# A change to a kernel

A Trainium2 kernel in raw Bass. Each change is traced through the code before it is run; then its result is given, and at the end why.

## The inputs

From the reference program:

~~~python
D_MODEL = 2048
BATCH = 1
SEQ = 512
DEPTH = 1
MEM_LEN = 256
EPS = 1e-6
HG_HEADS = 6
HG_DK = 128
HG_DV = 128
HG_WIDTH = HG_HEADS * HG_DK
HG_CHUNK = 64
DIL_GROUPS = ((128, 1), (512, 4), (2048, 16))
DIL_HEADS_PER_GROUP = 4
DIL_HEADS = DIL_HEADS_PER_GROUP * len(DIL_GROUPS)
DIL_HEAD_DIM = 64
DIL_WIDTH = DIL_HEADS * DIL_HEAD_DIM
DIL_QBLOCK = 128
ALIBI_MAX = 8.0
MEM_HEADS = 4
MEM_HEAD_DIM = 128
MEM_WIDTH = MEM_HEADS * MEM_HEAD_DIM
N_BRANCH = 3
MIX_WIDTH = HG_WIDTH + DIL_WIDTH + MEM_WIDTH
N_IN = 5 * HG_WIDTH + 3 * DIL_WIDTH + MEM_WIDTH + N_BRANCH * D_MODEL
PEER_HEADS = 8
PEER_NKEYS = 128
PEER_N_EXPERTS = PEER_NKEYS * PEER_NKEYS
PEER_HALF = 128
PEER_QDIM = 2 * PEER_HALF
PEER_TOPK = 16
PEER_TBLOCK = 64
kernel_name = "hybrid_hgrn2_dilated_mem_peer_encoder"
_drawn_inputs = setup_inputs
def setup_inputs(seed: int = 0) -> dict:
    key = jax.random.key(seed)
    ks = jax.random.split(key, 20)
    f32 = jnp.float32
    def nrm(k, shape, scale):
        return jax.random.normal(k, shape, f32) * scale
    D = D_MODEL
    return {
        "x": nrm(ks[0], (BATCH, SEQ, D), 1.0),
        "mem": nrm(ks[1], (BATCH, MEM_LEN, D), 1.0),
        "g_mix": 1.0 + nrm(ks[2], (DEPTH, D), 0.02),
        "w_in": nrm(ks[3], (DEPTH, D, N_IN), D ** -0.5),
        "b_gate": nrm(ks[4], (DEPTH, N_BRANCH * D), 0.02),
        "lb_fwd_logits": nrm(ks[5], (DEPTH + 1, HG_WIDTH), 0.1),
        "lb_bwd_logits": nrm(ks[6], (DEPTH + 1, HG_WIDTH), 0.1),
        "g_hgrn": 1.0 + nrm(ks[7], (DEPTH, HG_DV), 0.02),
        "w_mem_kv": nrm(ks[8], (DEPTH, D, 2 * MEM_WIDTH), D ** -0.5),
        "g_mem": 1.0 + nrm(ks[9], (DEPTH, D), 0.02),
        "w_up": nrm(ks[10], (DEPTH, MIX_WIDTH, D), MIX_WIDTH ** -0.5),
        "w_out": nrm(ks[11], (DEPTH, D, D), D ** -0.5),
        "g_ffn": 1.0 + nrm(ks[12], (DEPTH, D), 0.02),
        "w_peer_q": nrm(ks[13], (DEPTH, D, PEER_HEADS * PEER_QDIM), D ** -0.5),
        "peer_sub_keys": nrm(ks[14], (DEPTH, 2, PEER_NKEYS, PEER_HALF), PEER_HALF ** -0.5),
        "peer_u": nrm(ks[15], (DEPTH, PEER_N_EXPERTS, D), D ** -0.5),
        "peer_v": nrm(ks[16], (DEPTH, PEER_N_EXPERTS, D), 0.5),
        "g_final": 1.0 + nrm(ks[17], (D,), 0.02),
    }
def setup_inputs(seed=0):
    import zlib
    import numpy as np
    out = dict(_drawn_inputs(seed))
    spreads = {}
    factors = {'b_gate': 5.08, 'g_hgrn': 14.327, 'g_mem': 7.655, 'g_final': 7.988, 'g_ffn': 3.147}
    for name, (base, spread) in spreads.items():
        noise = np.random.default_rng([zlib.crc32(name.encode()), seed]).standard_normal(out[name].shape)
        drawn = base * np.exp(spread * noise) if base else spread * noise
        out[name] = __import__('jax').numpy.asarray(drawn.astype(out[name].dtype))
    for name, factor in factors.items():
        out[name] = (out[name] * factor).astype(out[name].dtype)
    return out
~~~

## The kernel

This version passes the check below. Parts that the changes do not touch are left out, as marked.

~~~python
from contextlib import ExitStack
import concourse.bass as bass
from concourse import mybir
ALU = mybir.AluOpType
ACT = mybir.ActivationFunctionType
F32 = mybir.dt.float32
F32R = mybir.dt.float32r
U32 = mybir.dt.uint32
I32 = mybir.dt.int32
AX_X = mybir.AxisListType.X
P = 128
D = 2048
KT = D // P
T = 512
TT = T // P
# ... lines 16 to 18 left out
HG = 6
DIL_G = 3
DIL_S = 2
MH = 4
PH = 8
TOPK = 16
# ... lines 25 to 28 left out
DMW = T + 3 * P
NEG = -3.0e38
N_KV = 2 * MH
# ... lines 32 to 41 stand in the diff
C_MG = C_MQ + N_MQ
C_D = C_MG + N_MEM_GATES
C_H = C_D + DIL_S * N_D
C_UP = C_H + HG * N_H
# ... lines 46 to 60 left out
DILATIONS = (1, 4, 16)
REACH = 64
C_ID, C_ONE, C_DM = 0, P, 2 * P
C_SCAN = C_DM + 3 * DMW
C_IOTA = C_SCAN + TT * (P + 1)
C_IO16 = C_IOTA + P
C_SL = C_IO16 + TOPK
NCONST = C_SL + 12
# ... lines 69 to 75 left out
    def __init__(self, sem, names, base=0):
        self.sem, self.names, self.n = sem, list(names), len(names)
# ... lines 78 to 80 left out
    def done(self, instruction, name):
        assert self.names[self.next % self.n] == name, (self.names[self.next % self.n], name)
        self.next += 1
        instruction.then_inc(self.sem, 1)
    def at(self, name, it=0):
        return it * self.n + (self.base + self.where[name])
    def wait(self, eng, name, it=0):
        eng.wait_ge(self.sem, self.at(name, it))
    def wait_iterations(self, eng, it):
        eng.wait_ge(self.sem, it * self.n + self.base)
def norm_names(r):
    act = ["sqrt"] + [f"hi{k}" for k in range(KT)]
    xn, lo = [f"xn{k}" for k in range(KT)], [f"lo{k}" for k in range(KT)]
# ... lines 94 to 99 left out
def mem_names():
    u = [(h, tt) for h in range(MH) for tt in range(TT)]
    pe = [f"vt{h}" for h in range(MH)] + [f"sc{h}{tt}" for h, tt in u[:2]]
    for k, (h, tt) in enumerate(u):
# ... lines 104 to 107 left out
    def steps(names, k):
        return [f"{s}{u[k][0]}{u[k][1]}" for s in names] if k < len(u) else []
    dve += steps(("mx", "nm"), 0) + steps(("mx", "nm"), 1) + steps(("rc", "sp"), 0)
    for k, (h, tt) in enumerate(u):
# ... lines 112 to 121 left out
    return at
GATHERS = gathers_at()
# ... lines 124 to 155 stand in the diff
    for l in range(7):
        if l < 6:
# ... lines 158 to 175 left out
def encoder_block_kernel(nc, x_t, mem_t, const, level_mask, params, sub_keys_t,
                         w_kv, w_in, w_up, w_out, w_pq, w_u, w_v, out_t):
    ctx = ExitStack()
    with ctx:
        def sb(name, shape, dt=F32):
            return ctx.enter_context(nc.sbuf_tensor(name, shape, dt))
        def sem(name):
            return ctx.enter_context(nc.semaphore(name))
# ... lines 184 to 203 left out
        cst = sb("constants", [P, NCONST])
# ... lines 205 to 207 left out
        small = sb("small", [P, 160])
        WA = 15400
        arena = sb("arena", [P, WA])
        ident = cst[:, C_ID:C_ID + P]
        ones = cst[:, C_ONE:C_ONE + P]
        dist = cst[:, C_DM:C_DM + 3 * DMW].rearrange("p (g w) -> p g w", g=3)
        scan_ones = cst[:, C_SCAN:C_SCAN + TT * (P + 1)]
        iota = cst[:, C_IOTA:C_IOTA + P]
        iota16 = cst[:, C_IO16:C_IO16 + TOPK]
        psum = ctx.enter_context(nc.psum_tensor("banks", [P, 8, T], F32))
        bank = [psum[:, b] for b in range(8)]
        y_sparse = psum[:, 4:8].rearrange("p a b -> p (a b)")
        acc = bank[0:2]
# ... lines 221 to 224 left out
        acc_free = sem("acc_free")
        consts_in = sem("consts_in")
        masks_in = sem("masks_in")
        mem_in = [sem(f"mem_in{b}") for b in range(2)]
        x_in = [sem(f"x_in{b}") for b in range(2)]
# ... lines 230 to 235 stand in the diff
        hg_out = sem("hg_out")
        mix_in = [sem(f"mix_in{b}") for b in range(2)]
# ... lines 238 to 280 left out
        odd_low = {r: Steps(sem(f"norm_pool{r}"), [f"lo{k}" for k in range(1, KT, 2)]) for r in (0, 2)}
        mp, md, ma = (Steps(sem(f"mem_{e}"), n) for e, n in zip(("pe", "dve", "act"), mem_names()))
        dp, dd, da = (Steps(sem(f"dil_{e}"), n, b) for e, n, b in zip(("pe", "dve", "act"), dil_names(), (0, 1, 0)))
        hp, hd, ha = (Steps(sem(f"hg_{e}"), n, b) for e, n, b in zip(("pe", "dve", "act"), hg_names(), (0, 1, 0)))
# ... lines 285 to 290 stand in the diff
            return nsq if r else nsq_mem
        def carve(at, *shape):
            n = 1
            for k in shape:
# ... lines 295 to 326 left out
        om = a(2, T)
        m_end = a.at
# ... lines 329 to 335 stand in the diff
        gst = carve(WA - 2 * T, 2, T)
        qkv = carve(WA - 2 * T - 9 * T, 3, 3, T)
# ... lines 338 to 342 left out
        hgt = a(T)
        hsg = a(T)
# ... lines 345 to 405 left out
        dsl = small[:, 8:14]
        dmx, dnm, ddd, ded, dsum = ([small[:, 80 + 32 * u + 4 * k:83 + 32 * u + 4 * k] for u in range(2)]
                                    for k in range(5))
        dzs, dw = (small[:, 16 + 4 * k:19 + 4 * k] for k in range(2))
# ... lines 410 to 492 left out
        def _(act):
            A = nc.scalar
# ... lines 495 to 499 left out
            def ahead(n, i, per, part):
                m = 2 * n + 4 + part
                round_half(i * (per // 2) + m // 4, m % 4)
            def chunk_ready(n, i, per):
                act.wait_ge(half_done, i * (2 * per) + (2 * n + 2))
# ... lines 505 to 510 left out
            act.dma_start(cst[:, C_DM:NCONST], const[:, C_DM:NCONST]).then_inc(masks_in, 16)
            act.dma_start(lmask[:], level_mask).then_inc(masks_in, 16)
            act.sem_inc(acc_free, 2)
# ... lines 514 to 518 left out
            def square_tile(r, src, k):
# ... lines 520 to 523 left out
                A.activation(ring[:, k % n], src[:, k], ACT.Square).then_inc(squared[r], 1)
# ... lines 525 to 545 left out
            A.activation(lbs[:, 24:48], lbs[:, 0:24], ACT.Exp).then_inc(lb_act, 1)
            act.wait_ge(summed[0], KT)
            norm[0][1].wait(act, f"lo{KT - 2}")
            odd_low[0].wait(act, f"lo{KT - 1}")
            for c in range(N_KV):
# ... lines 551 to 554 left out
                A.activation(kvm[:, c], acc[c % 2][:, 0:MEM], ACT.Copy).then_inc(acc_free, 1)
# ... lines 556 to 564 left out
            norm[1][1].wait(act, f"lo{KT - 1}")
            with act.Fori(0, N_MQ // 2) as i:
                for u in range(2):
                    ahead(C_MQ + u, i, 2, 0)
                    chunk_ready(C_MQ + u, i, 2)
                    A.activation(qm[:, 2 * i + u], acc[u][:], ACT.Copy).then_inc(acc_free, 1)
                    ahead(C_MQ + u, i, 2, 1)
            def gate_chunk_out(n, i, per, b, waited):
                act.wait_ge(gate_out[b], waited + 16)
                A.activation(gst[:, b], acc[n % 2][:], ACT.Copy).then_inc(acc_free, 1)
            def gate_store(n, i, per, b, tile):
                act.wait_ge(acc_free, i * per + (n + 3))
                act.dma_start(gate_dram[tile], gst[:, b]).then_inc(gate_out[b], 16)
            for h in range(MH):
                for tt in range(TT):
                    u = (h * TT + tt) % 2
                    md.wait(act, f"nm{h}{tt}")
# ... lines 582 to 584 left out
                    if k % 2 and k // 2 < 2 * N_MEM_GATES:
# ... lines 586 to 588 left out
                        if x % 2:
                            g = x // 2
                            chunk_ready(n, 0, 2)
                            gate_chunk_out(n, 0, 2, g % 2, 16 * (g // 2))
                            gate_store(n, 0, 2, g % 2, g)
                if h:
                    md.wait(act, f"ov{h - 1}")
# ... lines 596 to 611 stand in the diff
                    da.done(A.activation(ded[u], ddd[u], ACT.Exp), f"ed{q}")
                    for g in range(3):
                        lo, hi = (P * v for v in key_tiles(g, TRIPLES[q][0]))
                        da.done(A.activation(pd[:, u, g, lo:hi], pd[:, u, g, lo:hi], ACT.Exp, bias=dnm[u][:, g:g + 1],
                                             accum_out=dsum[u][:, g:g + 1]), f"ex{q}{g}")
# ... lines 617 to 679 stand in the diff
                        te = ht.rearrange("p a b -> p (a b)").rearrange("p (m c) -> p m c", c=blk)
                        ee = he.rearrange("p a b -> p (a b)").rearrange("p (m c) -> p m c", c=blk)
# ... lines 682 to 695 left out
                    if x == 12:
                        hp.wait(act, "o", i)
                        hd.wait(act, "sb0", i)
                        if last:
                            act.wait_ge(hg_out, 16 * (HG - 1) + 16)
                            act.dma_start(late[:, 0:HT - 1], mix_dram[HT:KT - 1].rearrange("k p t -> p k t"))\
                                .then_inc(mix_in[1], 16)
                        ha.done(A.activation(hosq, bank[6][:], ACT.Square), "sq")
                        sqrt_table()
                    if final:
                        for k in range(2):
# ... lines 707 to 715 stand in the diff
                    hd.wait(act, "o2", i)
                    act.dma_start(mix_dram[HG + MH + i], hres).then_inc(hg_out, 16)
            def mix_high(k):
                if k in (0, HT):
                    act.wait_ge(mix_in[k // HT], 32 if k == 0 else 16)
# ... lines 721 to 733 stand in the diff
            def merge_tile(u, i, last):
                if not last:
# ... lines 736 to 740 left out
                for b in range(3):
                    A.activation(gt[:, u, b], gt[:, u, b], ACT.Sigmoid, bias=bgc[:, u, b:b + 1]).then_inc(gates_made, 1)
# ... lines 743 to 751 left out
            for k in range(KT):
# ... lines 753 to 755 left out
                A.activation(xhi[:, k], merged[:, k], ACT.Copy).then_inc(merged_hi, 1)
                if k == 1:
                    ahead(C_UP + 1, E2, 2, 1)
            def out_tile(u, i, last):
# ... lines 760 to 767 left out
                A.activation(nsq[:, u], y[:, 2 * i + u], ACT.Square).then_inc(squared[2], 1)
# ... lines 769 to 778 left out
            norm[2][1].wait(act, f"lo{KT - 2}")
            odd_low[2].wait(act, f"lo{KT - 1}")
# ... lines 781 to 784 left out
            def query_chunk(u, i):
                chunk_ready(C_PQ + u, i, 2)
                A.activation(qpt[:, u], acc[u][:], ACT.Copy).then_inc(acc2_free, 1)
# ... lines 788 to 800 left out
            def expert_chunk(c, i, per, beside=None, after=None, staging=eg):
# ... lines 802 to 809 left out
                act.wait_ge(gelu_out[u], i * (8 * per) + 16 * (c // 2) + 16)
                A.activation(staging[:, u], acc[n % 2][:], ACT.Gelu).then_inc(acc2_free, 1)
                ahead(n, i, per, 1)
                act.wait_ge(acc2_free, i * per + (2 * PH + c + 3))
                act.dma_start(act_dram[i * per + c], staging[:, u]).then_inc(gelu_out[u], 16)
# ... lines 815 to 826 left out
            first = U_1 + U_2 + U_3
# ... lines 828 to 905 left out
        def _(dve):
# ... lines 907 to 928 left out
            sm = lbs[:, 60:72].rearrange("p (d h) -> p d h", d=2)
# ... lines 930 to 942 left out
            def norm_rest(r, src, width, gcol, his=None, lows=None):
# ... lines 944 to 955 left out
                def lo(k):
                    na_.wait(dve, f"hi{k}")
# ... lines 958 to 983 left out
            for h in range(MH):
                mp.wait(dve, f"vt{h}")
                md.done(V.tensor_copy(vm[:, :, h, :], bank[4 + h % 2][:, 0:MEM].rearrange("p (a b) -> p a b", a=MT)),
                        f"vm{h}")
            def save_output(h):
                if h >= 2:
                    dve.wait_ge(mem_out[h % 2], 16)
                mp.wait(dve, f"pv{h}{TT - 1}")
                md.done(V.tensor_copy(om[:, h % 2], bank[6 + h % 2][:]), f"ov{h}")
            units = [(h, tt) for h in range(MH) for tt in range(TT)]
            def mem_maximum(k):
                if k < len(units):
                    n, u = "%d%d" % units[k], k % 2
                    mp.wait(dve, f"sc{n}")
                    md.done(V.reduce_max(mxs[:, u:u + 1], bank[2 + u][:, 0:MEM], AX_X), f"mx{n}")
                    md.wait(dve, f"mx{n}")
                    md.done(V.tensor_scalar(mxs[:, 2 + u:3 + u], mxs[:, u:u + 1], -float(P) ** -0.5, None, ALU.mult),
                            f"nm{n}")
            def mem_weights(k):
                if k < len(units):
# ... lines 1004 to 1006 left out
                    md.wait(dve, f"rc{n}")
# ... lines 1008 to 1011 left out
            for k, (h, tt) in enumerate(units):
                mem_weights(k + 1)
                mp.wait(dve, f"pt{h}{tt}")
# ... lines 1015 to 1019 left out
            save_output(MH - 1)
            dve.wait_ge(masks_in, 32)
            V.memset(vp, 0.0).then_inc(pads_zero, 1)
            dve.wait_ge(pads_zero, 1)
# ... lines 1024 to 1047 stand in the diff
                    dd.wait(dve, f"mx{q}2", i)
                    dd.done(V.tensor_scalar(dnm[u], dmx[u], -1.0, None, ALU.mult), f"nm{q}")
                    dd.done(V.reduce_max(dmm, dmx[u], AX_X), f"mm{q}")
                    dd.wait(dve, f"mm{q}", i)
                    dd.done(V.tensor_scalar(ddd[u], dmx[u], dmm, None, ALU.subtract), f"dd{q}")
                def weights(q):
                    u = q % 2
                    da.wait(dve, f"ex{q}2", i)
                    dd.done(V.tensor_tensor(dzs, ded[u], dsum[u], ALU.mult), f"zs{q}")
                    dd.wait(dve, f"zs{q}", i)
                    dd.done(V.reduce_sum(dz, dzs, AX_X), f"z{q}")
                    dd.wait(dve, f"z{q}", i)
# ... lines 1060 to 1097 stand in the diff
                for d in range(2):
                    hd.wait(dve, f"f{d}", i)
                    hd.done(V.tensor_scalar(hk[:, d], hf[:, d], -1.0, 1.0, ALU.mult, ALU.add), f"k{d}")
                hd.wait(dve, "k1", i)
                hd.done(V.tensor_tensor(hksum, hk[:, 0], hk[:, 1], ALU.add), "ks")
                hp.wait(dve, "vt", i)
# ... lines 1104 to 1189 left out
                hd.wait(dve, "o1", i)
                hd.done(V.tensor_tensor(hres, hres, hsg, ALU.mult), "o2")
# ... lines 1192 to 1200 stand in the diff
            bg_v = prm[:, P_BG:P_BG + N_GATE].rearrange("p (b j) -> p b j", b=3)
            def merged_low(k):
                dve.wait_ge(merged_hi, k + 1)
                V.tensor_tensor(xlo[:, k], merged[:, k], xhi[:, k], ALU.subtract).then_inc(merged_lo, 1)
# ... lines 1205 to 1234 left out
            with dve.Fori(0, KT // 2) as i:
                for u in range(2):
# ... lines 1237 to 1239 left out
                    V.tensor_tensor(y[:, 2 * i + u], xres[:, u], acc[u][:], ALU.add).then_inc(out_read, 1)
                    dve.wait_ge(squared[2], 2 * i + (u + 1))
                    dve.wait_ge(summed[2], 2 * i + (u + 1))
                    V.tensor_tensor(nrm, nrm, nsq[:, u], ALU.add).then_inc(summed[2], 1)
# ... lines 1244 to 1288 left out
                tk.done(V.tensor_scalar(phi, pos, 4, None, ALU.logical_shift_right), "hi")
                tk.done(V.tensor_scalar(plo, pos, 15, None, ALU.bitwise_and), "lo")
# ... lines 1291 to 1329 left out
            with dve.Fori(0, NTB // 2) as i:
                def save_gates(q):
# ... lines 1332 to 1335 left out
                    for x in range(2):
                        pair = bank[2 + x][:].rearrange("p (t h j) -> p t h j", t=2, h=2)
# ... lines 1338 to 1413 left out
        def _(pe):
            M = nc.tensor
            def pe_loop(first, end):
                return nc.Fori(first, end, engines=bass.OrderedEngineSet([mybir.EngineType.PE]), hint_back_edge=True)
# ... lines 1418 to 1428 left out
            def chunk_half(n, i, per, x, width=T, halves=1, **operands):
                s = (2 * n + x) % 4
                ins = half(i * (2 * per) + (2 * n + x), s, acc[n % 2][:, 0:width], list(range(8)), 8 * x, x == 0,
                           x == 1, **operands)
                if halves:
                    ins.then_inc(half_done, halves)
# ... lines 1435 to 1437 left out
            def take_acc(n, i, per):
                pe.wait_ge(acc_free, i * per + (n + 1))
            def take_acc2(n, i, per):
                pe.wait_ge(acc2_free, i * per + (n - C_PQ + 1))
            def column_sum(r, width, steps):
                pe.wait_ge(summed[r], steps)
# ... lines 1444 to 1454 left out
            def tiles_split(r):
                return lambda k: (odd_low[r] if r in odd_low and k % 2 else norm[r][1]).wait(pe, f"lo{k}")
# ... lines 1457 to 1476 left out
            pe.wait_ge(acc_free, C_MG + 2)
            for h in range(MH):
                if h >= 2:
                    md.wait(pe, f"vm{h - 2}")
# ... lines 1481 to 1490 left out
            def mem_output(k):
                h, tt = units[k]
                md.wait(pe, f"ev{h}{tt}")
                if tt == 0 and h >= 2:
                    md.wait(pe, f"ov{h - 2}")
# ... lines 1496 to 1501 left out
            for k, (h, tt) in enumerate(units):
# ... lines 1503 to 1508 left out
                md.wait(pe, f"sp{h}{tt}")
                if k < 2:
                    md.wait(pe, f"vm{MH - 1}")
                for m in range(MT):
                    ins = M.transpose(bank[4 + u][:, P * m:P * m + P], pm[:, u, P * m:P * m + P], ident)
                mp.done(ins, f"pt{h}{tt}")
                if k:
                    mem_output(k - 1)
# ... lines 1517 to 1585 stand in the diff
                            ins = M.transpose(bank[2][:, P * tt:P * tt + P], hv[:, P * tt:P * tt + P], ident)
                        hp.done(ins, "vt")
# ... lines 1588 to 1610 left out
                    if x == 12:
                        hd.wait(pe, "sb0", i)
                        for tt in range(TT):
# ... lines 1614 to 1617 left out
                            if tt < TT - 1:
                                M.matmul(o, hst[:, 1, tt], hqs[:, 1, cols], start=(tt == 0), stop=False)
                            ins = M.matmul(o, hvn[:, tt], ham[:, tt], start=False, stop=True)
                        hp.done(ins, "o")
# ... lines 1622 to 1627 stand in the diff
                m = 4 * i + (2 * C_UP + 2 * u + x)
                if x == 0:
                    up.wait(pe, "m3", 2 * i + (u - 2))
                    half(m, 2 * u, bk[1], range(HG), 0, True, True, ready=ready)
# ... lines 1632 to 1652 left out
            def scores_of(u, i):
                pe.wait_ge(acc2_free, 2 * i + (u + 3))
                if u or not isinstance(i, int):
                    pe.wait_ge(score_saved, 2 * i + u)
                for tt in range(TT):
                    ins = M.matmul(bank[2 + u][:, P * tt:P * tt + P], qpt[:, u, P * tt:P * tt + P], skt[:, u],
                                   start=True, stop=True)
                ins.then_inc(score_done, 1)
# ... lines 1661 to 1693 left out
            first = U_1 + U_2 + U_3
# ... lines 1695 to 1710 left out
            def sub_block_products(s, par):
                first = isinstance(s, int) and s == 0
# ... lines 1713 to 1735 left out
def _constants():
# ... lines 1737 to 1740 left out
    gap = np.arange(DMW)[None, :] - 3 * P - np.arange(P)[:, None]
# ... lines 1742 to 1808 left out
~~~

## The check

Each version is built for the chip and then run in the instruction-level simulator with its race detector on. The run must end, and the outputs must be finite and agree with the reference within bounds. A version can fail by a data race, a semaphore race, a deadlock, NaN or inf, wrong values, a read of memory that it has not written, or a refusal by the build. The simulator fills memory that was never written with NaN and refuses most reads of bytes that still belong to an earlier tile. The race detector takes semaphore waits and drains, with what follows from them, as order. Queue order serves between TensorE's matmuls and transposes, except in the row-tile case below; on another engine it does not order a compute instruction's write after an earlier compute instruction's read, whatever the distance. It also counts as data races, when nothing orders them, two engines on one PSUM bank and 32-partition quadrant, reads included; two matmuls from different row tiles of one tiling mode into one bank and quadrant; and two Pool instructions in which different Q7 cores both read or both write the same 16 partitions, the cores being counted from each operand's start partition. A wait on an engine's compute instruction covers its earlier compute instructions. Most reads of SBUF or PSUM bytes last written under another tensor's name are refused, padding included.

## Change 1, to the kernel above

~~~diff
--- before.py
+++ after.py
@@ -32,10 +32,10 @@
 N_MQ = MH
 N_DIL = 3 * DIL_G
 N_MEM_GATES = 4
-N_DIL_GATES = 1
+N_DIL_GATES = 4
 N_D = N_DIL + N_DIL_GATES
 N_HGC = 5
-N_HG_GATES = 7
+N_HG_GATES = 6
 N_H = N_HGC + N_HG_GATES
 N_GATE = 3 * KT
 C_MQ = N_KV
@@ -124,32 +124,27 @@
 def rows_added_at(q):
     return [e for what, e in GATHERS.get(q - ROW_LAG, []) if what == "row"]
 def key_tiles(g, tt):
-    r = -(-REACH * DILATIONS[g] // P)
-    return max(0, tt - r), min(TT, tt + r + 1)
+    return (0, TT) if g == 0 else (tt, tt + 1)
 TRIPLES = [(tt, a) for tt in range(TT) for a in range(2)]
 def dil_names():
-    pe = [f"vt{g}" for g in range(3)]
-    dve = ["slopes"] + [f"vp{g}{a}" for g in range(3) for a in range(2)]
-    act = []
     n = len(TRIPLES)
-    pe += [f"sc{q}{g}" for q in range(2) for g in range(3)]
     def maxima(q):
         return [f"{s}{q}{g}" for g in range(3) for s in ("sm", "mx")] + [f"{s}{q}" for s in ("nm", "mm", "dd")]
     def weights(q):
-        return [f"{s}{q}" for s in ("zs", "z", "rz", "w")]
+        return [f"{s}{q}" for s in ("zs", "z", "rz", "w")] + [f"sp{q}{g}" for g in range(3)]
     def exps(q):
         return [f"ed{q}"] + [f"ex{q}{g}" for g in range(3)]
-    dve += maxima(0) + maxima(1) + weights(0)
-    act += exps(0) + exps(1)
+    def values(g):
+        return [f"vp{g}{a}" for a in range(2)]
+    pe = ["sc00", "sc01", "sc02", "vt0", "sc10", "sc11", "sc12", "vt1", "vt2"]
+    dve = ["slopes"] + maxima(0) + values(0) + maxima(1) + weights(0) + values(1) + values(2)
+    act = exps(0) + exps(1)
     for q in range(n):
-        pe += [f"{s}{r}{g}" for s, r in (("pt", q), ("sc", q + 2), ("pv", q)) if r < n for g in range(3)]
-        dve += [f"sp{q}{g}" for g in range(3)] + [f"ev{q}0"]
-        if q + 1 < n:
-            dve += weights(q + 1)
-        if q + 2 < n:
-            dve += maxima(q + 2)
+        pe += [f"{s}{r}{g}" for s, r in (("pt", q), ("sc", q + 2)) if r < n for g in range(3)]
+        pe += [f"pv{q // 2}{g}" for g in range(3)] if q % 2 else []
+        dve += [f"ev{q}0"] + ([f"od{q // 2 - 1}"] if q and q % 2 == 0 else []) + (weights(q + 1) if q + 1 < n else []) + (maxima(q + 2) if q + 2 < n else [])
         act += [f"ev{q}1", f"ev{q}2"] + (exps(q + 2) if q + 2 < n else [])
-    return pe, dve + [f"od{g}" for g in range(3)], act
+    return pe, dve + [f"od{TT - 1}"], act
 def hg_names():
     dve = ["par", "f0", "f1", "k0", "k1", "ks", "vn", "sc0", "sc1", "t00", "t01", "a0"]
     act = ["ln0", "ln1"]
@@ -230,6 +225,7 @@
         lb_dve = sem("lower_bound_dve")
         lb_act = sem("lower_bound_act")
         pads_zero = sem("pads_zero")
+        dil_tables = sem("dilated_distance_tables")
         gate_out = [sem(f"gate_columns_out{b}") for b in range(2)]
         mem_out = [sem(f"mem_out{b}") for b in range(2)]
         dil_out = sem("dil_out")
@@ -285,6 +281,14 @@
         UP = ["bg", "m1", "m2", "m3", "a1", "a2"]
         up = Steps(sem("merge_dve"), UP, 2 * len(UP))
         tk = Steps(sem("topk_dve"), topk_names(), 1)
+        def by_class(v):
+            return v.rearrange("p (u s r) -> p r s u", r=4, s=4)
+        def in_order(v):
+            return v.rearrange("p (r s u) -> p r s u", r=4, s=4)
+        def dil_scores(g):
+            return bank[2] if g == 0 else bank[3][:, P * (g - 1):P * g]
+        def dil_turned(g):
+            return bank[4] if g == 0 else bank[7][:, P * (g - 1):P * g]
         def mix_tile(k):
             return early(k) if k < HT else hres if k == KT - 1 else late[:, k - HT]
         def squares_of(r):
@@ -329,7 +333,7 @@
         kvm = carve(KT * T, N_KV, MEM)
         a = Area()
         pd = a(2, 3, T)
-        ptd = a(3, TT, P)
+        ptd = a(2, TT + 2, P)
         od = a(3, T)
         vp = a(3, 2, TT, P)
         assert a.at <= WA - 11 * T
@@ -596,16 +600,17 @@
                     act.dma_start(mix_dram[HG + h - 1], om[:, (h - 1) % 2]).then_inc(mem_out[(h - 1) % 2], 16)
             md.wait(act, f"ov{MH - 1}")
             act.dma_start(mix_dram[HG + MH - 1], om[:, (MH - 1) % 2]).then_inc(mem_out[(MH - 1) % 2], 16)
-            with act.Fori(0, DIL_S) as i:
+            for i in range(DIL_S):
+                first = C_D + i * N_D
                 for c in range(N_DIL):
-                    n = C_D + c
-                    ahead(n, i, N_D, 0)
-                    chunk_ready(n, i, N_D)
+                    n = first + c
+                    ahead(n, 0, 2, 0)
+                    chunk_ready(n, 0, 2)
                     if c == 0:
                         dd.wait_iterations(act, i)
-                    A.activation(qkv[:, c // 3, c % 3], acc[n % 2][:], ACT.Copy,
+                    A.activation(in_order(qkv[:, c // 3, c % 3]), by_class(acc[n % 2]), ACT.Copy,
                                  scale=0.125 if c < 3 else 1.0).then_inc(acc_free, 1)
-                    ahead(n, i, N_D, 1)
+                    ahead(n, 0, 2, 1)
                 def exponentials(q):
                     u = q % 2
                     dd.wait(act, f"dd{q}", i)
@@ -617,63 +622,63 @@
                 exponentials(0)
                 exponentials(1)
                 for q in range(len(TRIPLES)):
-                    if q < 2 * N_DIL_GATES:
-                        x = q // 2
-                        n = C_D + N_DIL + x
-                        ahead(n, i, N_D, q % 2)
-                        if q % 2:
-                            chunk_ready(n, i, N_D)
-                            gate_chunk_out(n, i, N_D, x % 2, i * (16 * ((N_DIL_GATES + 1 - x % 2) // 2))
-                                           + 16 * (N_MEM_GATES // 2 + x // 2))
-                            gate_store(n, i, N_D, x % 2, i * N_DIL_GATES + (N_MEM_GATES + x))
                     for g in range(1, 3):
-                        lo, hi = key_tiles(g, TRIPLES[q][0])
-                        dp.wait(act, f"pt{q}{g}", i)
-                        da.done(A.activation(ptd[:, g, lo:hi],
-                                             bank[2 + g][:, P * lo:P * hi].rearrange("p (a b) -> p a b", b=P),
-                                             ACT.Copy), f"ev{q}{g}")
+                        dp.wait(act, f"pt{q}2", i)
+                        da.done(A.activation(ptd[:, q % 2, TT - 1 + g], dil_turned(g), ACT.Copy), f"ev{q}{g}")
+                    x = q // 2
+                    n = first + N_DIL + x
+                    ahead(n, 0, 2, q % 2)
+                    if q % 2:
+                        chunk_ready(n, 0, 2)
+                        tile = N_MEM_GATES + i * N_DIL_GATES + x
+                        gate_chunk_out(n, 0, 2, x % 2, 16 * (tile // 2))
+                        gate_store(n, 0, 2, x % 2, tile)
                     if q + 2 < len(TRIPLES):
                         exponentials(q + 2)
-                dd.wait(act, "od2", i)
+                dd.wait(act, f"od{TT - 1}", i)
                 act.dma_start(dil_tiles[i], od).then_inc(dil_out, 16)
-            before_hg = [N_MEM_GATES // 2 + DIL_S * ((N_DIL_GATES + 1 - b) // 2) for b in range(2)]
+            before_hg = [N_MEM_GATES // 2 + DIL_S * N_DIL_GATES // 2 for b in range(2)]
             act.wait_ge(dil_out, 16 * DIL_S + 16)
             act.wait_ge(mem_out[0], 32)
             act.wait_ge(mem_out[1], 32)
             act.wait_ge(pads_zero, 4)
             act.dma_start(early_a[:], mix_dram[0:2].rearrange("k p t -> p k t")).then_inc(mix_in[0], 16)
             act.dma_start(early_b[:], mix_dram[2:HT].rearrange("k p t -> p k t")).then_inc(mix_in[0], 16)
-            def hg_head(i, last=False):
-                for c in range(N_HGC):
-                    n = C_H + c
+            def hg_head(p, v, last=False):
+                i = 2 * p + v
+                per = 2 * N_H
+                first = C_H + N_H * v
+                for c in range(N_HGC - 1):
+                    n = first + c
                     a_ = acc[n % 2]
-                    ahead(n, i, N_H, 0)
-                    chunk_ready(n, i, N_H)
+                    ahead(n, p, per, 0)
+                    chunk_ready(n, p, per)
                     if c == 0:
                         hd.wait_iterations(act, i)
                         A.activation(hq, a_[:], ACT.Copy).then_inc(acc_free, 1)
                     elif c == 1:
                         A.activation(hv, a_[:], ACT.Copy).then_inc(acc_free, 1)
-                    elif c < 4:
+                    else:
                         A.activation(hf[:, c - 2], a_[:], ACT.Sigmoid).then_inc(acc_free, 1)
-                    else:
-                        A.activation(hgt, a_[:], ACT.Copy)
-                        A.activation(hsg, a_[:], ACT.Sigmoid).then_inc(acc_free, 1)
-                    ahead(n, i, N_H, 1)
+                    ahead(n, p, per, 1)
                 for d in range(2):
                     hd.wait(act, f"f{d}", i)
                     ha.done(A.activation(hlf[:, d, :, 1:P + 1], hf[:, d].rearrange("p (a b) -> p a b", a=TT),
                                          ACT.Ln), f"ln{d}")
-                for x in range(2 * N_HG_GATES):
-                    n = C_H + N_HGC + x // 2
-                    final = last and x == 2 * N_HG_GATES - 1
+                for x in range(2 * N_HG_GATES + 2):
+                    n = first + N_HGC - 1 + x // 2
+                    final = last and x == 2 * N_HG_GATES + 1
                     if not final:
-                        ahead(n, i, N_H, x % 2)
-                    if x % 2:
-                        g = x // 2
-                        chunk_ready(n, i, N_H)
-                        gate_chunk_out(n, i, N_H, g % 2, i * (16 * ((N_HG_GATES + 1 - g % 2) // 2))
-                                       + (16 * (g // 2) + 16 * before_hg[g % 2]))
+                        ahead(n, p, per, x % 2)
+                    g = x // 2 - 1
+                    if x == 1:
+                        chunk_ready(n, p, per)
+                        A.activation(hgt, acc[n % 2][:], ACT.Copy)
+                        A.activation(hsg, acc[n % 2][:], ACT.Sigmoid).then_inc(acc_free, 1)
+                    elif x % 2:
+                        chunk_ready(n, p, per)
+                        gate_chunk_out(n, p, per, g % 2, p * (16 * N_HG_GATES)
+                                       + 16 * ((v * N_HG_GATES + g) // 2 + before_hg[g % 2]))
                     l = x - 1
                     if 0 <= l < 7:
                         blk = 2 * LEVELS[l]
@@ -707,9 +712,10 @@
                             mix_high(k)
                         hd.wait(act, "ms", i)
                         ha.done(A.activation(hr, hr, ACT.Sqrt), "sqrt")
-                        ahead(n, i, N_H, x % 2)
-                    if x % 2:
-                        gate_store(n, i, N_H, g % 2, i * N_HG_GATES + (N_MEM_GATES + DIL_S * N_DIL_GATES + g))
+                        ahead(n, p, per, x % 2)
+                    if x % 2 and x > 1:
+                        gate_store(n, p, per, g % 2, p * (2 * N_HG_GATES)
+                                   + (v * N_HG_GATES + N_MEM_GATES + DIL_S * N_DIL_GATES + g))
                 if not last:
                     hd.wait(act, "ms", i)
                     ha.done(A.activation(hr, hr, ACT.Sqrt), "sqrt")
@@ -721,13 +727,15 @@
                 if k == KT - 1:
                     hd.wait(act, "o2", HG - 1)
                 A.activation(xhi[:, k], mix_tile(k), ACT.Copy).then_inc(mix_hi, 1)
-            with act.Fori(0, HG - 1) as i:
-                hg_head(i)
-            hg_head(HG - 1, True)
+            with act.Fori(0, HG // 2 - 1) as p:
+                for v in range(2):
+                    hg_head(p, v)
+            hg_head(HG // 2 - 1, 0)
+            hg_head(HG // 2 - 1, 1, True)
             for k in range(2, KT):
                 mix_high(k)
             for b in range(2):
-                act.wait_ge(gate_out[b], 16 * (before_hg[b] + HG * ((N_HG_GATES + 1 - b) // 2)) + 16)
+                act.wait_ge(gate_out[b], 16 * (before_hg[b] + HG * N_HG_GATES // 2) + 16)
             act.dma_start(gt[:, 0], gate_cols[0]).then_inc(gate_in[0], 16)
             act.dma_start(xres[:, 0], x_t[:, 0]).then_inc(xres_in[0], 16)
             act.dma_start(skt, sub_keys_t).then_inc(sub_keys_in, 16)
@@ -1024,24 +1032,50 @@
             dve.wait_ge(mem_out[0], 32)
             dve.wait_ge(mem_out[1], 32)
             md.wait(dve, f"ov{MH - 1}")
-            with dve.Fori(0, DIL_S) as i:
-                dd.done(V.tensor_copy(dsl, cst[:, bass.ds(C_SL + 6 * i, 6)]), "slopes")
-                for g in range(3):
+            made = [0]
+            def table_step(ins):
+                made[0] += 1
+                ins.then_inc(dil_tables, 1)
+                dve.wait_ge(dil_tables, made[0])
+            place = pd[:, 0, 0, 0:P]
+            apart = pd[:, 0, 1, 0:P]
+            far = pd[:, 1].rearrange("p a b -> p (a b)")[:, 0:7 * P]
+            near, middle, wide = dist[:, 0, 0:7 * P], dist[:, 1, 3 * P:4 * P], dist[:, 2, 3 * P:4 * P]
+            table_step(V.tensor_scalar(place.rearrange("p (s u) -> p s u", s=4), iota.rearrange("p (u s) -> p s u", s=4),
+                                       4.0, None, ALU.mult))
+            table_step(V.tensor_tensor(apart, place, ident, ALU.mult))
+            table_step(V.reduce_sum(small[:, 78:79], apart, AX_X))
+            table_step(V.tensor_scalar(apart, place, small[:, 78:79], None, ALU.subtract))
+            for k in range(7):
+                table_step(V.tensor_scalar(near[:, P * k:P * k + P], apart, float(k - 3), None, ALU.add))
+            table_step(V.scalar_tensor_tensor(near, near, -1.0, near, ALU.mult, ALU.max))
+            table_step(V.scalar_tensor_tensor(apart, apart, -1.0, apart, ALU.mult, ALU.max))
+            for out, gap, g in ((near, near, 0), (middle, apart, 1)):
+                beyond = far[:, 0:gap.shape[1]]
+                table_step(V.tensor_scalar(beyond, gap, float(REACH * DILATIONS[g]) + 0.5, 1e32, ALU.is_gt, ALU.mult))
+                table_step(V.tensor_tensor(out, gap, beyond, ALU.max))
+            table_step(V.memset(wide, 1e32))
+            for s in range(4):
+                same = slice(32 * s, 32 * s + 32)
+                table_step(V.tensor_copy(wide[same, same], apart[same, same]))
+            for i in range(DIL_S):
+                dd.done(V.tensor_copy(dsl, cst[:, C_SL + 6 * i:C_SL + 6 * i + 6]), "slopes")
+                dd.wait(dve, "slopes", i)
+                def values(g):
                     dp.wait(dve, f"vt{g}", i)
                     for a_ in range(2):
-                        vals = bank[2 + g][:].rearrange("p (s c) -> p s c", s=TT)
+                        vals = bank[5 + g % 2][:].rearrange("p (s c) -> p s c", s=TT)
                         dd.done(V.tensor_copy(vp[:, g, a_, :, 64 * a_:64 * a_ + 64], vals[:, :, 64 * a_:64 * a_ + 64]),
                                 f"vp{g}{a_}")
-                dd.wait(dve, "slopes", i)
                 def maxima(q):
                     tt, a_ = TRIPLES[q]
                     u = q % 2
                     for g in range(3):
                         lo, hi = (P * v for v in key_tiles(g, tt))
-                        dp.wait(dve, f"sc{q}{g}", i)
+                        dp.wait(dve, f"sc{q}{2 if g else 0}", i)
                         dd.done(V.scalar_tensor_tensor(pd[:, u, g, lo:hi],
                                                        dist[:, g, 3 * P - P * tt + lo:3 * P - P * tt + hi],
-                                                       dsl[:, 2 * g + a_:2 * g + a_ + 1], bank[2 + g][:, lo:hi],
+                                                       dsl[:, 2 * g + a_:2 * g + a_ + 1], dil_scores(g),
                                                        ALU.mult, ALU.add), f"sm{q}{g}")
                         dd.wait(dve, f"sm{q}{g}", i)
                         dd.done(V.reduce_max(dmx[u][:, g:g + 1], pd[:, u, g, lo:hi], AX_X), f"mx{q}{g}")
@@ -1060,38 +1094,44 @@
                     dd.done(V.reciprocal(drz, dz), f"rz{q}")
                     dd.wait(dve, f"rz{q}", i)
                     dd.done(V.tensor_scalar(dw, ded[u], drz, None, ALU.mult), f"w{q}")
+                    dd.wait(dve, f"w{q}", i)
+                    for g in range(3):
+                        lo, hi = (P * v for v in key_tiles(g, TRIPLES[q][0]))
+                        dd.done(V.tensor_scalar(pd[:, u, g, lo:hi], pd[:, u, g, lo:hi], dw[:, g:g + 1], None,
+                                                ALU.mult), f"sp{q}{g}")
                 maxima(0)
+                values(0)
                 maxima(1)
                 weights(0)
-                for q, (tt, a_) in enumerate(TRIPLES):
-                    u = q % 2
-                    dd.wait(dve, f"w{q}", i)
-                    for g in range(3):
-                        lo, hi = (P * v for v in key_tiles(g, tt))
-                        dd.done(V.tensor_scalar(pd[:, u, g, lo:hi], pd[:, u, g, lo:hi], dw[:, g:g + 1], None,
-                                                ALU.mult), f"sp{q}{g}")
-                    lo, hi = key_tiles(0, tt)
+                values(1)
+                values(2)
+                def outputs(tt):
+                    dp.wait(dve, f"pv{tt}2", i)
+                    dd.done(V.tensor_copy(od.rearrange("p g (u s r) -> p g r s u", r=4, s=4)[:, :, tt],
+                                          bank[5 + tt % 2][:, 0:3 * P].rearrange("p (g s u) -> p g s u", g=3, s=4)),
+                            f"od{tt}")
+                dve.wait_ge(dil_out, 16 * i + 16)
+                for q in range(len(TRIPLES)):
                     dp.wait(dve, f"pt{q}0", i)
-                    dd.done(V.tensor_copy(ptd[:, 0, lo:hi],
-                                          bank[2][:, P * lo:P * hi].rearrange("p (a b) -> p a b", b=P)), f"ev{q}0")
+                    dd.done(V.tensor_copy(ptd[:, q % 2, 0:TT], dil_turned(0).rearrange("p (a b) -> p a b", b=P)), f"ev{q}0")
+                    if q and q % 2 == 0:
+                        outputs(q // 2 - 1)
                     if q + 1 < len(TRIPLES):
                         weights(q + 1)
                     if q + 2 < len(TRIPLES):
                         maxima(q + 2)
-                dve.wait_ge(dil_out, 16 * i + 16)
-                dp.wait(dve, f"pv{len(TRIPLES) - 1}2", i)
-                for g in range(3):
-                    dd.done(V.tensor_copy(od[:, g], bank[5 + g][:]), f"od{g}")
+                outputs(TT - 1)
             dd.wait_iterations(dve, DIL_S)
             dve.wait_ge(dil_out, 16 * DIL_S + 16)
-            dp.wait(dve, f"pv{len(TRIPLES) - 1}2", DIL_S - 1)
+            dp.wait(dve, f"pv{TT - 1}2", DIL_S - 1)
             for d in range(2):
                 V.memset(hlf[:, d, :, 0:1], 0.0).then_inc(pads_zero, 1)
             V.memset(hst, 0.0).then_inc(pads_zero, 1)
-            def hg_head(i, last=False):
+            def hg_head(pair, v, last=False):
+                i = 2 * pair + v
                 hd.done(V.tensor_copy(hpar, lbt[:, i]), "par")
                 for d in range(2):
-                    dve.wait_ge(acc_free, i * N_H + (C_H + 2 + d + 3))
+                    dve.wait_ge(acc_free, pair * (2 * N_H) + (C_H + N_H * v + 2 + d + 3))
                     hd.wait(dve, "par", i)
                     hd.done(V.tensor_scalar(hf[:, d], hf[:, d], hpar[:, 2 * d + 1:2 * d + 2], hpar[:, 2 * d:2 * d + 1],
                                             ALU.mult, ALU.add), f"f{d}")
@@ -1192,9 +1232,11 @@
             def mix_low(k):
                 dve.wait_ge(mix_hi, k + 1)
                 V.tensor_tensor(xlo[:, k], mix_tile(k), xhi[:, k], ALU.subtract).then_inc(mix_lo, 1)
-            with dve.Fori(0, HG - 1) as i:
-                hg_head(i)
-            hg_head(HG - 1, True)
+            with dve.Fori(0, HG // 2 - 1) as pair:
+                for v in range(2):
+                    hg_head(pair, v)
+            hg_head(HG // 2 - 1, 0)
+            hg_head(HG // 2 - 1, 1, True)
             for k in range(HT, KT):
                 mix_low(k)
             dve.wait_ge(mix_lo, KT)
@@ -1517,69 +1559,90 @@
                 if k + 2 < len(units):
                     mem_scores(k + 2)
             mem_output(len(units) - 1)
-            with pe_loop(0, DIL_S) as i:
-                for c in range(N_DIL):
-                    take_acc(C_D + c, i, N_D)
-                    for x in range(2):
-                        chunk_half(C_D + c, i, N_D, x)
-                pe.wait_ge(acc_free, i * N_D + (C_D + N_DIL + 2))
-                dd.wait_iterations(pe, i)
-                md.wait(pe, f"ov{MH - 1}")
-                pe.wait_ge(pads_zero, 1)
-                for g in range(3):
-                    for st in range(TT):
-                        ins = M.transpose(bank[2 + g][:, P * st:P * st + P], qkv[:, 2, g, P * st:P * st + P], ident)
-                    dp.done(ins, f"vt{g}")
-                def scores_of(q, after):
+            for i in range(DIL_S):
+                first = C_D + i * N_D
+                def scores_of(q):
                     tt, a_ = TRIPLES[q]
                     r = slice(64 * a_, 64 * a_ + 64)
                     for g in range(3):
                         lo, hi = (P * v for v in key_tiles(g, tt))
-                        steps = da if g and after.startswith("ev") else dd
-                        steps.wait(pe, f"{after}{g}" + ("1" if q == 0 else ""), i)
-                        dp.done(M.matmul(bank[2 + g][:, lo:hi], qkv[r, 0, g, P * tt:P * tt + P], qkv[r, 1, g, lo:hi],
+                        if q:
+                            dd.wait(pe, f"sm{q - 1}{2 if g else 0}", i)
+                        dp.done(M.matmul(dil_scores(g), qkv[r, 0, g, P * tt:P * tt + P], qkv[r, 1, g, lo:hi],
                                          start=True, stop=True), f"sc{q}{g}")
-                scores_of(0, "vp")
-                scores_of(1, "sm0")
+                def values_turned(g):
+                    pe.wait_ge(acc_free, first + 6 + g + 3)
+                    if g == 2:
+                        dd.wait(pe, "vp01", i)
+                    for st in range(TT):
+                        ins = M.transpose(bank[5 + g % 2][:, P * st:P * st + P], qkv[:, 2, g, P * st:P * st + P], ident)
+                    dp.done(ins, f"vt{g}")
+                for c in range(N_DIL):
+                    take_acc(first + c, 0, 2)
+                    for x in range(2):
+                        chunk_half(first + c, 0, 2, x)
+                    if c == 6:
+                        dd.wait_iterations(pe, i)
+                        md.wait(pe, f"ov{MH - 1}")
+                        pe.wait_ge(acc_free, first + 5 + 3)
+                        scores_of(0)
+                    if c == 7:
+                        values_turned(0)
+                        scores_of(1)
+                    if c == 8:
+                        values_turned(1)
                 for q, (tt, a_) in enumerate(TRIPLES):
-                    if q < 2 * N_DIL_GATES:
-                        n = C_D + N_DIL + q // 2
+                    n = first + N_DIL + q // 2
+                    if q == 0:
+                        take_acc(n, 0, 2)
+                        chunk_half(n, 0, 2, 0)
+                        values_turned(2)
+                    for g in range(3):
+                        dd.wait(pe, f"sp{q}{g}", i)
+                        if q:
+                            (da if g else dd).wait(pe, f"ev{q - 1}{2 if g else 0}", i)
+                        lo, hi = key_tiles(g, tt)
+                        for st in range(lo, hi):
+                            ins = M.transpose(dil_turned(g)[:, P * (st - lo):P * (st - lo) + P],
+                                              pd[:, q % 2, g, P * st:P * st + P], ident)
+                        dp.done(ins, f"pt{q}{g}")
+                    if q:
                         if q % 2 == 0:
-                            take_acc(n, i, N_D)
-                        chunk_half(n, i, N_D, q % 2)
-                    for g in range(3):
-                        if q + 1 < len(TRIPLES):
-                            dd.wait(pe, f"sm{q + 1}{g}", i)
-                        dd.wait(pe, f"sp{q}{g}", i)
-                        for st in range(*key_tiles(g, tt)):
-                            ins = M.transpose(bank[2 + g][:, P * st:P * st + P], pd[:, q % 2, g, P * st:P * st + P],
-                                              ident)
-                        dp.done(ins, f"pt{q}{g}")
+                            take_acc(n, 0, 2)
+                        chunk_half(n, 0, 2, q % 2)
                     if q + 2 < len(TRIPLES):
-                        scores_of(q + 2, f"ev{q}")
-                    for g in range(3):
-                        lo, hi = key_tiles(g, tt)
-                        (da if g else dd).wait(pe, f"ev{q}{g}", i)
-                        for st in range(lo, hi):
-                            ins = M.matmul(bank[5 + g][:, P * tt:P * tt + P], vp[:, g, a_, st], ptd[:, g, st],
-                                           start=(a_ == 0 and st == lo), stop=(a_ == 1 and st == hi - 1))
-                        dp.done(ins, f"pv{q}{g}")
+                        scores_of(q + 2)
+                    if a_:
+                        if tt >= 2:
+                            dd.wait(pe, f"od{tt - 2}", i)
+                        for g in range(3):
+                            lo, hi = key_tiles(g, tt)
+                            for b in range(2):
+                                (da if g else dd).wait(pe, f"ev{q - 1 + b}{g}", i)
+                                for st in range(lo, hi):
+                                    ins = M.matmul(bank[5 + tt % 2][:, P * g:P * g + P], vp[:, g, b, st],
+                                                   ptd[:, b, st if g == 0 else TT - 1 + g],
+                                                   start=(b == 0 and st == lo), stop=(b == 1 and st == hi - 1))
+                            dp.done(ins, f"pv{tt}{g}")
             dd.wait_iterations(pe, DIL_S)
-            with pe_loop(0, HG) as i:
-                for c in range(N_HGC):
-                    take_acc(C_H + c, i, N_H)
+            def hg_head(p, v):
+                i = 2 * p + v
+                per = 2 * N_H
+                first = C_H + N_H * v
+                for c in range(N_HGC - 1):
+                    take_acc(first + c, p, per)
                     for x in range(2):
-                        chunk_half(C_H + c, i, N_H, x)
+                        chunk_half(first + c, p, per, x)
                 def per_tile(out, lhs, rhs, name):
                     for tt in range(TT):
                         ins = M.matmul(out[:, P * tt:P * tt + P], lhs[:, P * tt:P * tt + P],
                                        rhs[:, P * tt:P * tt + P], start=True, stop=True)
                     hp.done(ins, name)
-                for x in range(2 * N_HG_GATES):
-                    n = C_H + N_HGC + x // 2
+                for x in range(2 * N_HG_GATES + 2):
+                    n = first + N_HGC - 1 + x // 2
                     if x % 2 == 0:
-                        take_acc(n, i, N_H)
-                    chunk_half(n, i, N_H, x % 2)
+                        take_acc(n, p, per)
+                    chunk_half(n, p, per, x % 2)
                     if x == 0:
                         hd.wait_iterations(pe, i)
                         for tt in range(TT):
@@ -1622,6 +1685,9 @@
                     if x == 13:
                         ha.wait(pe, "sq", i)
                         hp.done(M.matmul(bank[7][:], ones, hosq, start=True, stop=True), "nm")
+            with pe_loop(0, HG // 2) as p:
+                for v in range(2):
+                    hg_head(p, v)
             pe.wait_ge(acc_free, C_UP + 2)
             def merge_half(u, i, x, halves=1, ready=None):
                 bk = [b[:] for b in bank[3 * u:3 * u + 3]]
~~~

### Trace

1. Hunks in order.
- Constants: N_DIL_GATES 1→4, N_HG_GATES 7→6.
- `key_tiles` and `dil_names`: group 0 takes all four tiles, groups 1 and 2 one. `sp` moves into `weights`, and `pv`/`od` are named per tt.
- New semaphore `dil_tables`, helpers `by_class`, `in_order`, `dil_scores` (banks 2, 3), `dil_turned` (banks 4, 7).
- `ptd` becomes (2, 6, P).
- ACT dilated part: unrolled, permuted qkv copies, gates spread over eight q. ACT `hg_head`: pairs, hgt chunk moved to x==1.
- DVE: distance tables built in `dist` with scratch in `pd` and `small[:,78]`; per-tt outputs; paired heads.
- PE: scores, value transposes, turned weights and outputs rescheduled; paired heads.

2. Counts. Gates: 4+2·4+6·6=48=3·KT. C_MG=12, C_D=16, N_D=13, C_H=42, N_H=11, C_UP=108. The old values were 16+20=36 and 36+72=108, so C_UP is unchanged. N_D and N_H are odd, so a rolled loop would flip acc parity. The dilated loop is unrolled (first=16, 29, called with i=0). Heads run in pairs with per=22: 2·per=44 is a multiple of 4, so slot `(2*n+x)%4` holds, and per//2=11 rounds of 4 halves is 44. Streaming closes.

3. `gate_out`. Memory gates leave 16+32=48 on each buffer. Dilated tile 4 waits 16·2+16=48, tile 5 the same, tile 11 waits 16·5+16=96. `before_hg`=2+4=6. Head p=0,v=0,g=0 waits 112, which is 16+16·6. v=1,g=0 waits 16·(3+6)+16=160, after three more. p=1 adds 96, six stores. The last wait is 16·(6+18)+16=400, i.e. 24 stores plus 16. Store index at p=2,v=1,g=5: 24+6+4+8+5=47. Exact.

4. Space and views. `ptd` 2·6·128=1536=3·4·128, so later offsets stay. Scratch `far` is 896 of 1536 columns; `near` is DMW=896.

5. Does the table scratch in `pd` overwrite memory-attention data still in use? Before it, DVE has waited `mp` pv33 (in `save_output`), `mem_out` 32 twice and ov3. pv33 covers all PE reads, the stores of om are complete, and ACT's exponentials feed pv33. Each `table_step` is followed by `dve.wait_ge(dil_tables, made[0])`, so the in-place chain has no stale read or unordered write. `masks_in` 32 covers iota and dist. Other uses of `small[:,78]` are left out; the printed slots 80 and up and 8..24 miss it.

6. Table values. Position (r,s,u) holds token 16u+4s+r. `place`=4·(4u+s). Multiplying by ident and reducing gives the partition's own place, so `apart` is key minus query in one class. For group 0 the slice starts at 3P−P·tt, block k=3+st−tt, and k−3=st−tt is the class difference: correct. Past 64.5 it becomes 1e32. Group 1 sees same-class keys only (gap a multiple of 4), cut at 256.5, slice 3P:4P. Group 2 needs equal s: `wide` is 1e32 with four 32×32 diagonal blocks, starts 0/32/64/96 equal on both sides. Reach 1024 exceeds 512. The host constants for exact inclusion of 64 and distance scale are left out. 1e32 times a slope stays finite and the diagonal keeps each maximum finite.

7. Name order. PE issues sc0*, vt0, sc1*, vt1, vt2, then pt q, sc q+2, pv on odd q, as the list says. DVE: slopes, maxima0, vp0*, maxima1, weights0 with sp0*, vp1*, vp2*, then ev, od, weights, maxima; last od3. ACT: ev q1, ev q2, exps. The assertions in `done` hold.

8. Scores. q=0 uses rows 0–63, q=1 rows 64–127, both into bank 2: a row-tile clash? sc10 waits sm00, which waited sc00, so they are ordered. Bank 3 holds groups 1 and 2: DVE waits sc{q}2 before either read, and PE waits sm{q-1}2 before either write. start on group 2 clears only bits, and group 1 is finished data. For i=1, `dd.wait_iterations(pe, 1)` covers q=7.

9. Turned weights. Bank 4: pt{q}0 waits ev{q-1}0 (DVE). Bank 7: groups 1 and 2 wait ev{q-1}2, and ACT waits pt{q}2 before reading either. At q=0 of i=1, PE itself waited ev71 and ev72 in pv3. `pd` slot reuse: maxima(q+2) waits sc{q+2}0, issued after pt{q}2 on PE, so that wait covers the transposes.

10. Outputs. pv0 (q=1) writes bank 5, last holding vt2. It waits ev00, after vp20/vp21 on DVE; ev also covers the `vp` writes. vt2 itself waits vp01. Bank 6 for tt=1 follows vp1*. pv2 waits od0 and pv3 waits od1. `ptd[:,0]` rewritten at q=2: DVE waits pt20 and ACT pt22, both issued after pv0. Slots 4 and 5 serve groups 1 and 2. The three accumulation groups in one bank run one after another. `od` is scattered back to 16u+4s+tt, and its first write follows `dil_out` 16·i+16.

11. DVE scratch: `dw` is rewritten at w{q+1} after waiting rz{q+1}, later than sp{q}. `dmm`, `dz`, `drz` and `dzs` likewise sit behind a later own-engine wait. `dnm`/`ddd` of q+2 follow weights(q+1), which waited ex{q+1}2. `dsl` at i=1 follows waits past sm72.

12. Deadlock? PE c=7 follows sc0, needing chunk 5 copied: acc_free 16+8=24=2+22. Chunk 8 follows sc1, needing sm0*; DVE reaches them from sc0 alone. ACT at q=1 waits pt12 and then half (25,1), which PE issues right after pt1. PE at q=4 needs chunk first+9, copied by ACT at q=1. At q=6 it needs first+10, copied at q=3. DVE loop q needs pt{q}0, ex{q+1}2, sc{q+2} and, at even q from 2 on, pv{q/2-1}2, all issued without waiting on that loop's end. No cycle.

13. Removed `pads_zero` wait on PE: ev00 comes after the memset on DVE, so it is covered.

14. hv is turned at x==0 after `take_acc(first+4)`: acc_free≥first+5 means chunk first+2 copied, so hv (chunk first+1) is in. hgt/hsg are written at x==1; silu and o2 follow DVE's waits for x2{d}, which ACT issues at x==8. DVE f0 waits chunk first+2: C_H+N_H·v+2+3, correct for both v. ACT's writes for the next head follow hd.wait_iterations(2p+v). PE x==4 needs chunk first+4, freed at ACT x==1. The level lines are left out but keep their x numbers: 14 slots before and now.

15. Weighing. No fault is established. The riskiest new access is pv0 into bank 5 over the turned values, closed by the wait on ev00. Residual risk lies in unseen lines: host tables, `small` column 78, weight order. The forecast is a pass.

Verdict before the run: it passes the check (chance of passing: 80 in 100).

### Result

The version passed the check. It also gave the right result on a Trainium2 chip.

## Why change 1 passed

A near version failed with a data race:

~~~text
PsumBankConflict: PSUM bank conflict (core 0): DVE READ(banks) and the earlier PE WRITE(banks) both use PSUM bank 3, partitions 0-31, and nothing orders them: the earlier instruction is PE instruction #1203 and engine DVE is only synchronized with PE instructions through #1202.
Prior Instruction I-12453 :  PE Matmult out=[dt.float32@banks_set+1664:[[4096, 128], [1, 128]]] in=[dt.float32@arena_set+12328:[[15400, 64], [1, 128]], dt.float32@arena_set+10792:[[15400, 64], [1, 128]]] start_tensor_calc=True stop_tensor_calc=True tile_size=(64, 128) tile_position=(0, 0)  update:S[dil_pe]++1
[cut]
~~~

From that version to this one (the hunks that bear on the fault; 6 others are left out):

~~~diff
--- before.py
+++ after.py
@@ -288,5 +289,5 @@
             return bank[2] if g == 0 else bank[3][:, P * (g - 1):P * g]
         def dil_turned(g):
-            return bank[4] if g == 0 else bank[3][:, P * (g + 1):P * (g + 2)]
+            return bank[4] if g == 0 else bank[7][:, P * (g - 1):P * g]
         def mix_tile(k):
             return early(k) if k < HT else hres if k == KT - 1 else late[:, k - HT]
@@ -623,7 +624,6 @@
                 for q in range(len(TRIPLES)):
                     for g in range(1, 3):
-                        lo, hi = key_tiles(g, TRIPLES[q][0])
-                        dp.wait(act, f"pt{q}{g}", i)
-                        da.done(A.activation(ptd[:, g, lo], dil_turned(g), ACT.Copy), f"ev{q}{g}")
+                        dp.wait(act, f"pt{q}2", i)
+                        da.done(A.activation(ptd[:, q % 2, TT - 1 + g], dil_turned(g), ACT.Copy), f"ev{q}{g}")
                     x = q // 2
                     n = first + N_DIL + x
@@ -1073,5 +1073,5 @@
                     for g in range(3):
                         lo, hi = (P * v for v in key_tiles(g, tt))
-                        dp.wait(dve, f"sc{q}{g}", i)
+                        dp.wait(dve, f"sc{q}{2 if g else 0}", i)
                         dd.done(V.scalar_tensor_tensor(pd[:, u, g, lo:hi],
                                                        dist[:, g, 3 * P - P * tt + lo:3 * P - P * tt + hi],
@@ -1565,11 +1568,13 @@
                         lo, hi = (P * v for v in key_tiles(g, tt))
                         if q:
-                            dd.wait(pe, f"sm{q - 1}{g}", i)
+                            dd.wait(pe, f"sm{q - 1}{2 if g else 0}", i)
                         dp.done(M.matmul(dil_scores(g), qkv[r, 0, g, P * tt:P * tt + P], qkv[r, 1, g, lo:hi],
                                          start=True, stop=True), f"sc{q}{g}")
                 def values_turned(g):
                     pe.wait_ge(acc_free, first + 6 + g + 3)
+                    if g == 2:
+                        dd.wait(pe, "vp01", i)
                     for st in range(TT):
-                        ins = M.transpose(bank[5 + g][:, P * st:P * st + P], qkv[:, 2, g, P * st:P * st + P], ident)
+                        ins = M.transpose(bank[5 + g % 2][:, P * st:P * st + P], qkv[:, 2, g, P * st:P * st + P], ident)
                     dp.done(ins, f"vt{g}")
                 for c in range(N_DIL):
@@ -1596,5 +1601,5 @@
                         dd.wait(pe, f"sp{q}{g}", i)
                         if q:
-                            (da if g else dd).wait(pe, f"ev{q - 1}{g}", i)
+                            (da if g else dd).wait(pe, f"ev{q - 1}{2 if g else 0}", i)
                         lo, hi = key_tiles(g, tt)
                         for st in range(lo, hi):
~~~

The easiest place to break is bank 3, which `dil_scores` shares between groups 1 and 2. PE writes both products back to back while DVE consumes them one at a time.

The near version waited for `f"sc{q}{g}"`. The message's write starts at column 1664 = 3·512+128, the group 2 half. Its operands are 10792 = 9768+1024 and 12328 = 9768+1536+1024, that is `qkv[r, 0, 2]` and `qkv[r, 1, 2]` at tile 0, rows from 0: sc02. DVE was synchronized only through #1202, likely sc01, so the read is likely sm01, of the other columns.

`dp.wait(dve, f"sc{q}{2 if g else 0}", i)` puts both writes before either read. In the other direction, `dd.wait(pe, f"sm{q - 1}{2 if g else 0}", i)` holds both next writes until both reads are done. For the turned weights, now in bank 7, ACT waits for `f"pt{q}2"` and PE for ev{q-1}2.

The deciding rule, in the PSUM skill page and in the message, counts by bank and 32-partition quadrant, not by address. The page reports a collision as a hardware error. The near version on a chip: not run.

The trace in hindsight. The forecast was right. Step 8 decided it: it names both waits on bank 3, and step 9 does the same for bank 7. Step 15 ranked pv0 in bank 5 as riskiest, while the near run broke in bank 3; that is a ranking, not a false fact. Step 6 left the host constants open, step 5 the other uses of `small[:,78]`, step 14 the level lines. The pass and the chip result settle that none of these spoils the result for the tested inputs.

To carry over. When a change packs results of several groups into one PSUM bank, check that each reader on another engine waits for the last write into that bank and quadrant, and that the next write waits for the last read, even where the columns are disjoint.
